# A change to a kernel

A Trainium2 kernel in Tile for eight cores. Each change is traced through the code before it is run; then its result is given, and at the end why.

## The inputs

From the reference program:

~~~python
D_MODEL = 2048
BATCH = 1
SEQ = 512
DEPTH = 1
D_MIX = D_MODEL
D_CONV = D_MIX // 2
CONV_WIDTH = 3
N_HEADS = 8
HEAD_DIM = 128
D_ATTN = N_HEADS * HEAD_DIM
N_KV_HEADS = 2
GQA_GROUP = N_HEADS // N_KV_HEADS
D_KV = N_KV_HEADS * HEAD_DIM
N_BRANCH = 3
CMP_LEN = 32
CMP_STRIDE = 16
CMP_HIDDEN = 256
SLC_LEN = 64
N_SLC = 16
WINDOW = 512
Q_BLOCK = 128
ROPE_THETA = 10000.0
D_FF = 4 * D_MODEL
EPS = 1e-6
FORCE_BONUS = 1e4
D_IN = 3 * D_CONV + D_ATTN + 2 * N_BRANCH * D_KV + N_BRANCH * N_HEADS
kernel_name = "hybrid_shortconv_nsa_adaln_block"
_drawn_inputs = setup_float32
def setup_float32(seed: int = 0) -> dict:
    key = jax.random.key(0)
    ks = jax.random.split(key, 24)
    f32 = jnp.float32
    def nrm(k, shape, s):
        return jax.random.normal(k, shape, f32) * s
    L = DEPTH
    return {
        "x": nrm(ks[0], (BATCH, SEQ, D_MODEL), 1.0),
        "c": nrm(ks[1], (BATCH, D_MODEL), 1.0),
        "w_ada": nrm(ks[2], (L, D_MODEL, 6 * D_MODEL), 0.5 * D_MODEL ** -0.5),
        "b_ada": nrm(ks[3], (L, 6 * D_MODEL), 0.02),
        "norm1_g": 1.0 + nrm(ks[4], (L, D_MODEL), 0.02),
        "w_in": nrm(ks[5], (L, D_MODEL, D_IN), D_MODEL ** -0.5),
        "conv_w": nrm(ks[6], (L, CONV_WIDTH, D_CONV), CONV_WIDTH ** -0.5),
        "conv_b": nrm(ks[7], (L, D_CONV), 0.02),
        "cmp_pe_k": nrm(ks[8], (L, CMP_LEN, HEAD_DIM), 0.1),
        "cmp_pe_v": nrm(ks[9], (L, CMP_LEN, HEAD_DIM), 0.1),
        "cmp_w1_k": nrm(ks[10], (L, CMP_LEN * HEAD_DIM, CMP_HIDDEN), (CMP_LEN * HEAD_DIM) ** -0.5),
        "cmp_w2_k": nrm(ks[11], (L, CMP_HIDDEN, HEAD_DIM), CMP_HIDDEN ** -0.5),
        "cmp_w1_v": nrm(ks[12], (L, CMP_LEN * HEAD_DIM, CMP_HIDDEN), (CMP_LEN * HEAD_DIM) ** -0.5),
        "cmp_w2_v": nrm(ks[13], (L, CMP_HIDDEN, HEAD_DIM), CMP_HIDDEN ** -0.5),
        "gnorm_conv_g": 1.0 + nrm(ks[14], (L, D_CONV), 0.02),
        "gnorm_attn_g": 1.0 + nrm(ks[15], (L, D_ATTN), 0.02),
        "w_out": nrm(ks[16], (L, D_MIX, D_MODEL), D_MIX ** -0.5),
        "norm2_g": 1.0 + nrm(ks[17], (L, D_MODEL), 0.02),
        "w_ff1": nrm(ks[18], (L, D_MODEL, D_FF), D_MODEL ** -0.5),
        "w_ff2": nrm(ks[19], (L, D_FF, D_MODEL), D_FF ** -0.5),
        "normf_g": 1.0 + nrm(ks[20], (D_MODEL,), 0.02),
    }
def setup_float32(seed=0):
    import zlib
    import numpy as np
    out = dict(_drawn_inputs(seed))
    spreads = {}
    factors = {'norm1_g': 7.133,
     'conv_b': 191.53,
     'cmp_pe_k': 8.0,
     'cmp_pe_v': 13.234,
     'gnorm_conv_g': 112.316,
     'gnorm_attn_g': 109.901,
     'norm2_g': 18.091,
     'normf_g': 24.011}
    for name, (base, spread) in spreads.items():
        noise = np.random.default_rng([zlib.crc32(name.encode()), seed]).standard_normal(out[name].shape)
        drawn = base * np.exp(spread * noise) if base else spread * noise
        out[name] = __import__('jax').numpy.asarray(drawn.astype(out[name].dtype))
    for name, factor in factors.items():
        out[name] = (out[name] * factor).astype(out[name].dtype)
    return out
def setup_inputs():
    return {k: jnp.asarray(v).astype(jnp.bfloat16) for k, v in setup_float32(0).items()}
~~~

## The kernel

This version passes the check below. Parts that the changes do not touch are left out, as marked.

~~~python
import numpy as np
import ml_dtypes
import concourse.bass as bass
from concourse import mybir
BF = mybir.dt.bfloat16
F32 = mybir.dt.float32
FP = mybir.dt.float16
ALU = mybir.AluOpType
ACT = mybir.ActivationFunctionType
AX = mybir.AxisListType
EPS = 1e-6
ALL = [list(range(8))]
EIGHT = ("core_a", "core_b", "hbm")
def input_shard_spec():
    return {
        "norm1_g": (None, EIGHT),
        "norm2_g": (None, EIGHT),
        "conv_w": (None, None, EIGHT),
        "conv_b": (None, EIGHT),
        "gnorm_conv_g": (None, EIGHT),
        "gnorm_attn_g": (None, EIGHT),
        "normf_g": (EIGHT,),
# ... lines 23 to 30 left out
def _tables():
# ... lines 32 to 41 left out
    for c in range(4):
        for n in range(31):
            cb[:, c, n] = np.where(16 * n + 31 <= c * 128 + p, 0.0, -1e9)
    tab = np.concatenate([cos, sin, rot, np.eye(128)], axis=1).astype(np.float16)
    msk = np.concatenate([causal, cb.reshape(128, 512), np.eye(128)], axis=1)
    return tab, msk.astype(ml_dtypes.bfloat16)
def kernel(tc, ins, outs):
    nc = tc.nc
    V, S, G, P, SP = nc.vector, nc.scalar, nc.gpsimd, nc.tensor, nc.sync
    out = outs[0]
    ET = mybir.EngineType
    tab_np, msk_np = _tables()
    d_tab = nc.inline_tensor(tab_np, name="tabs")
    d_msk = nc.inline_tensor(msk_np, name="masks")
    cc_np = np.zeros((8, 128, 2), np.float32)
    for r in range(8):
        e = 1.0 if [0, 0, 1, 1, 2, 3, 4, 5][r] % 2 == 0 else 0.0
        cc_np[r, :, 0] = e
        cc_np[r, :, 1] = 1.0 - e
    d_cc = nc.inline_tensor(cc_np, name="corec")
    pidA = S.partition_id()
    pidV = V.partition_id()
    chain = []
    def wload(o, i, depth=3):
        ins_ = SP.dma_start(out=o, in_=i)
        if len(chain) >= depth:
            tc.add_manual_dep(
                ins_.ins,
                chain[-depth].ins.name,
                mybir.DependencyInfo(mybir.DependencyClass.Sync, mybir.DependencyReason.DATA),
                reason="dma depth",
            )
        chain.append(ins_)
        return ins_
    pending = []
    def fill(ns):
        t = 0
        while pending and t < ns:
            try:
                t += next(pending[0])
            except StopIteration:
                pending.pop(0)
    def drain(gen):
        if gen in pending:
            while pending[0] is not gen:
                fill(1)
            while pending and pending[0] is gen:
                fill(1)
    with (
        tc.sbuf_pool(name="keep", bufs=1) as K,
        tc.psum_pool(name="ps", bufs=1) as PS,
        tc.manual_schedule(engines={ET.PE, ET.DVE, ET.Activation, ET.Pool}),
    ):
        def ps(tag, shape, dt=F32):
            n = {"mm": 2, "s": 3, "t": 2, "o": 1}[tag]
            return PS.tile(shape, dt, tag=tag, bufs=n, name="ps_" + tag)
        ident = K.tile([128, 128], BF, name="ident")
        idf = K.tile([128, 128], F32, name="idf")
        cc = K.tile([128, 2], F32, name="cc")
        mhalf = K.tile([128, 4], F32, name="mhalf")
        ones = K.tile([128, 1], BF, name="ones")
        wff1 = K.tile([128, 16, 1024], BF, name="wff1")
        vec = K.tile([128, 40], F32, name="vec")
        xo = K.tile([128, 4, 256], BF, name="xo")
        g12 = K.tile([128, 2, 256], BF, name="g12")
        nfB = K.tile([128, 256], F32, name="nfB")
        m2 = K.tile([128, 4], F32, name="m2")
        x1 = K.tile([128, 4, 256], F32, name="x1")
        e1 = K.tile([128, 8, 4], F32, name="e1")
        hb = K.tile([128, 4 * 8 * 259], BF, name="hb")
        hT = hb[:, 0:8192].bitcast(FP).rearrange("p (k t) -> p k t", k=16)
        h2T = hb[:].rearrange("p (c r f) -> p c r f", c=4, r=8)
        h2p = [K.tile([128, 259], BF, name=f"h2p{c}") for c in range(4)]
        x1b = [K.tile([128, 256], BF, name=f"x1b{c}") for c in range(4)]
        jk2 = K.tile([128, 256], BF, name="jk2")
        V.memset(mhalf[:], -0.5)
        V.memset(ones[:], 1.0)
        def rsq(o, ss, scale, tmp):
            V.tensor_scalar(out=tmp, in0=ss, scalar1=scale, scalar2=EPS, op0=ALU.mult, op1=ALU.add)
            G.tensor_tensor(out=o, in0=tmp, in1=mhalf[:, 0 : o.shape[-1]], op=ALU.pow)
        with tc.sbuf_pool(name="early", bufs=1) as E, tc.sbuf_pool(name="wk", bufs=2) as W:
            tab = E.tile([128, 1280], FP, name="tab")
            msk = E.tile([128, 640], BF, name="msk")
            cosT, sinT = tab[:, 0:512], tab[:, 512:1024]
            rotM, identF = tab[:, 1024:1152], tab[:, 1152:1280]
            causal = msk[:, 0:128]
            cmpb = msk[:, 128:640].rearrange("p (c n) -> p c n", c=4)
            ycA = E.tile([128, 8, 516], BF, name="ycA")
            yaA = [E.tile([128, 8, 129], BF, name=f"yaA{c}") for c in range(4)]
            wgA = E.tile([128, 8, 48], BF, name="wgA")
            kvA = E.tile([128, 8, 512], FP, name="kvA")
            hidA = E.tile([128, 8, 62], F32, name="hidA")
            ctx1 = tc.collective(
                replica_groups=ALL,
                shared_outs=[e1[:], wgA[:], kvA[:], hidA[:], ycA[:]]
                + [t[:] for t in yaA] + [hb[:]],
                sems=13,
            )
            cc1 = ctx1.__enter__()
            sem = list(cc1.sems)
            def ag(o, i, pat="R p f -> S p R f", a2a=False):
                s = sem.pop(0)
                kw = dict(rearrange=pat) if a2a else dict(repeat=pat)
                inc = cc1.remote_dma_broadcast_einops(o, i, remote_sem=s, **kw)
                cc1.wait_inc(s, inc, acquire=[o])
            crow = E.tile([16, 128], BF, name="crow")
            rows1 = E.tile([14, 128], BF, name="rows1")
            rows2 = E.tile([26, 128], BF, name="rows2")
            ada1 = E.tile([128, 16, 2, 256], BF, tag="b16", bufs=2, name="ada")
            x = E.tile([128, 4, 2048], BF, tag="b16", bufs=2, name="x")
            asrc = ins["w_ada"][0, :, :].rearrange("(k p) (j m) -> p k j m", p=128, j=6)
            S.dma_start(out=ident[:], in_=d_msk[:, 640:768])
            S.dma_start(out=crow[:], in_=ins["c"][0, :].rearrange("(k p) -> k p", p=128))
            warm = E.tile([128, 4], F32, name="warm")
            S.activation(warm[:], mhalf[:], ACT.Tanh)
            S.dma_start(out=rows1[12:14, :], in_=ins["norm1_g"][0, :].rearrange("(k p) -> k p", p=128))
            bsrc = ins["b_ada"][0, :].rearrange("(j s h m) -> h s j m", j=6, s=8, h=2)
            for h in range(2):
                S.dma_start(out=rows1[6 * h : 6 * h + 6, :], in_=bsrc[h, bass.ds(pidA, 1), :, :])
            def xload(c):
                wload(x[:, c, :], ins["x"][0, c * 128 : (c + 1) * 128, :])
            xload(0)
            pidS = SP.partition_id()
            xload(1)
            def ada_load(t, js):
                for kh in range(2):
                    for n, j in enumerate(js):
                        wload(
                            t[:, 8 * kh : 8 * kh + 8, n, :],
                            asrc[:, 8 * kh : 8 * kh + 8, j, bass.ds(pidS * 256, 256)],
                        )
            ada_load(ada1, [0, 1])
            for c in (2, 3):
                xload(c)
            wsrc = ins["w_in"][0, :, :].rearrange("(k p) n -> p k n", p=128)
            wkv = E.tile([128, 16, 256], BF, tag="w8", bufs=2, name="wkv")
            fsel = pidS // 2 + pidS // 5 + pidS // 7
            wkv_ = []
            for kh in range(2):
                wkv_ += [None]
                wkv_[kh] = wload(wkv[:, 8 * kh : 8 * kh + 8, :], wsrc[:, 8 * kh : 8 * kh + 8, bass.ds(4096 + fsel * 256, 256)])
            SP.dma_start(out=tab[:], in_=d_tab[:, :])
            SP.dma_start(out=cc[:], in_=d_cc[bass.ds(pidS, 1), :, :].rearrange("o p f -> (o p) f"))
            wgp = E.tile([128, 2, 24], BF, name="wgp")
            SP.dma_start(
                out=wgp[:],
                in_=ins["w_in"][0, bass.ds(pidS * 256, 256), 5632:5656].rearrange("(h p) n -> p h n", p=128),
            )
            wqc = [E.tile([128, 16, 128], BF, tag="wqc", bufs=4, name=f"wqc{n}") for n in range(4)]
            wload(wqc[0][:], wsrc[:, :, bass.ds(3072 + pidS * 128, 128)])
            isk = (pidS // 2) % 2 == 0
            isv = (pidS // 2) % 2 == 1
            def either(out_, k_, v_):
                a_ = SP.dma_start(out=out_, in_=k_, cond=isk)
                b_ = SP.dma_start(out=out_, in_=v_, cond=isv)
                tc.declare_no_dep(b_.ins, a_.ins, reason="only one of the two runs")
            either(rows2[8:24, :], ins["cmp_pe_k"][0, :, :], ins["cmp_pe_v"][0, :, :])
            cw1 = E.tile([128, 16, 256], BF, tag="w8", bufs=2, name="cw1")
            for kh in range(2):
                either(
                    cw1[:, 8 * kh : 8 * kh + 8, :],
                    *[
                        ins[nm][0, :, :].rearrange("(l p) n -> p l n", p=128)[:, 8 * kh : 8 * kh + 8, :]
                        for nm in ("cmp_w1_k", "cmp_w1_v")
                    ],
                )
            for n, off in ((1, 1024), (2, 2048)):
                for kh in range(2):
                    wload(
                        wqc[n][:, 8 * kh : 8 * kh + 8, :],
                        wsrc[:, 8 * kh : 8 * kh + 8, bass.ds(off + pidS * 128, 128)],
                    )
            SP.dma_start(out=msk[:], in_=d_msk[:, 0:640])
            wb_ = [
                wload(wqc[3][:, 8 * kh : 8 * kh + 8, :], wsrc[:, 8 * kh : 8 * kh + 8, bass.ds(pidS * 128, 128)])
                for kh in range(2)
            ]
            cw2 = E.tile([128, 2, 2, 128], BF, name="cw2")
            for n, nm in enumerate(("cmp_w2_k", "cmp_w2_v")):
                SP.dma_start(out=cw2[:, n, :, :], in_=ins[nm][0, :, :].rearrange("(t p) n -> p t n", p=128))
            ada2 = E.tile([128, 16, 2, 256], BF, tag="b16", bufs=2, name="ada2")
            ada_load(ada2, [2, 5])
            wout = E.tile([128, 16, 256], BF, tag="w8", bufs=2, name="wout")
            wosrc = ins["w_out"][0, :, :].rearrange("(k p) n -> p k n", p=128)
            for kh in range(2):
                wload(wout[:, 8 * kh : 8 * kh + 8, :], wosrc[:, 8 * kh : 8 * kh + 8, :])
            ada3 = E.tile([128, 16, 2, 256], BF, tag="b16", bufs=2, name="ada3")
            ada_load(ada3, [3, 4])
            f1src = ins["w_ff1"][0, :, :].rearrange("(k p) n -> p k n", p=128)
            for mp in range(4):
                for kh in range(2):
                    wload(
                        wff1[:, 8 * kh : 8 * kh + 8, 256 * mp : 256 * mp + 256],
                        f1src[:, 8 * kh : 8 * kh + 8, 256 * mp : 256 * mp + 256],
                        depth=2,
                    )
            def b_of(j):
                return vec[:, j : j + 7 : 6]
            def gemv(t, pg):
                for kt in range(16):
                    for n in range(2):
                        for h in range(2):
                            P.matmul(
                                pg[:, 2 * n + h : 2 * n + h + 1],
                                lhsT=t[:, kt, n, h * 128 : (h + 1) * 128], rhs=sc[:, kt : kt + 1],
                                start=(kt == 0 and n == 0 and h == 0), stop=(kt == 15 and n == 1 and h == 1),
                            )
                            yield 33
            def steps(g, n=1000):
                for _ in range(n):
                    if next(g, None) is None:
                        return
            rr = [W.tile([128, 1], F32, bufs=4, name="r") for _ in range(4)]
            jk = E.tile([128, 2048], BF, tag="jkz", name="jk")
            def xsq(c, na=1088):
                sa = W.tile([128, 1], F32, name="sa")
                sb = W.tile([128, 1], F32, name="sb")
                S.activation(jk[:, 0:na], x[:, c, 0:na], ACT.Square, accum_out=sa[:])
                V.scalar_tensor_tensor(
                    out=jk[:, na:2048], in0=x[:, c, na:2048], scalar=1.0, in1=x[:, c, na:2048],
                    op0=ALU.mult, op1=ALU.mult, accum_out=sb[:],
                )
                tmp = W.tile([128, 1], F32, name="tmp")
                V.tensor_scalar(out=tmp[:], in0=sb[:], scalar1=sa[:], scalar2=None, op0=ALU.add)
                rsq(rr[c][:], tmp[:], 1.0 / 2048, tmp[:])
            def xdg(c):
                dg = W.tile([128, 128], FP, name="dg")
                V.tensor_scalar(out=dg[:], in0=ident[:], scalar1=rr[c][:], scalar2=None, op0=ALU.mult)
                return dg
            def modulate(kt):
                R, h = kt // 2, kt % 2
                if kt % 4 == 3:
                    S.activation(
                        hT[:, kt, :], hT[:, kt, :], ACT.Identity, bias=e1[:, R, 2 + h : 3 + h],
                        scale=e1[:, R, h : h + 1],
                    )
                else:
                    V.tensor_scalar(
                        out=hT[:, kt, :], in0=hT[:, kt, :], scalar1=e1[:, R, h : h + 1],
                        scalar2=e1[:, R, 2 + h : 3 + h], op0=ALU.mult, op1=ALU.add,
                    )
            def xtrans(c, dg, then=None):
                for kq in range(4):
                    pt = ps("mm" if kq % 2 else "s", [128, 4, 128])
                    for k in range(4):
                        kt = 4 * kq + k
                        P.matmul(
                            pt[:, k, :], lhsT=x[:, c, kt * 128 : (kt + 1) * 128], rhs=dg[:],
                            start=True, stop=True,
                        )
                    dst = hT[:, 4 * kq : 4 * kq + 4, c * 128 : (c + 1) * 128]
                    if kq % 2 == 0:
                        S.copy(dst, pt[:])
                    else:
                        V.tensor_copy(dst, pt[:])
                    if then and kq:
                        for kt in range(4 * kq - 4, 4 * kq):
                            then(kt)
                if then:
                    for kt in range(12, 16):
                        then(kt)
            xsq(0)
            pc = ps("t", [128, 16], BF)
            P.transpose(pc[:], crow[:], ident[0:16, 0:16])
            cT = E.tile([128, 16], F32, name="cT")
            V.tensor_copy(cT[:], pc[:])
            th = E.tile([128, 16], F32, name="th")
            S.activation(th[:], cT[:], ACT.Tanh, scale=0.5)
            V.tensor_scalar(out=th[:], in0=th[:], scalar1=0.5, scalar2=0.5, op0=ALU.mult, op1=ALU.add)
            sc = E.tile([128, 16], FP, name="sc")
            V.tensor_tensor(out=sc[:], in0=th[:], in1=cT[:], op=ALU.mult)
            pv = ps("t", [128, 14], BF)
            P.transpose(pv[:], rows1[:], ident[0:14, 0:14])
            V.tensor_copy(vec[:, 0:14], pv[:])
            V.tensor_copy(idf[:], ident[:])
            xsq(1)
            pg = ps("t", [128, 4])
            e1p = E.tile([128, 4], F32, name="e1p")
            t1 = E.tile([128, 2], F32, name="t1")
            xtrans(0, xdg(0))
            ge1 = gemv(ada1, pg)
            steps(ge1, 32)
            S.dma_start(out=rows2[0:2, :], in_=ins["norm2_g"][0, :].rearrange("(k p) -> k p", p=128))
            S.dma_start(out=rows2[2:5, :], in_=ins["conv_w"][0, :, :])
            xtrans(1, xdg(1))
            steps(ge1)
            V.tensor_tensor(out=e1p[:, 2:4], in0=pg[:, 0:2], in1=b_of(0), op=ALU.add)
            V.tensor_tensor(out=t1[:], in0=pg[:, 2:4], in1=b_of(1), op=ALU.add)
            e1done = V.scalar_tensor_tensor(
                out=e1p[:, 0:2], in0=t1[:], scalar=1.0, in1=vec[:, 12:14], op0=ALU.add, op1=ALU.mult
            )
            tc.add_manual_dep(
                wkv_[0].ins, e1done.ins.name,
                mybir.DependencyInfo(mybir.DependencyClass.Sync, mybir.DependencyReason.DATA),
                reason="exchange first",
            )
            ag(e1[:], e1p[:])
            xsq(2)
            xsq(3)
            pwm = ps("o", [128, 512])
            for _ in range(7):
                P.matmul(pwm[:], lhsT=ident[:], rhs=x[:, 0, 0:512], start=True, stop=True)
            xtrans(2, xdg(2))
            xtrans(3, xdg(3), modulate)
            ag(wgA[:], wgp[:].rearrange("p h n -> p (h n)"))
            S.dma_start(out=rows2[5:6, :], in_=ins["conv_b"][:, :])
            S.dma_start(out=rows2[6:7, :], in_=ins["gnorm_conv_g"][:, :])
            S.dma_start(out=rows2[7:8, :], in_=ins["gnorm_attn_g"][:, :])
            S.dma_start(out=rows2[24:26, :], in_=ins["normf_g"][:].rearrange("(k p) -> k p", p=128))
            ckv = E.tile([128, 512], FP, tag="c1", name="ckv")
            skv = E.tile([128, 512], FP, tag="c2", name="skv")
            V.tensor_scalar(out=ckv[:], in0=cosT, scalar1=cc[:, 0:1], scalar2=cc[:, 1:2], op0=ALU.mult, op1=ALU.add)
            V.tensor_scalar(out=skv[:], in0=sinT, scalar1=cc[:, 0:1], scalar2=None, op0=ALU.mult)
            V.tensor_copy(xo[:], x[:, :, bass.ds(pidV * 256, 256)])
            def projg(w, pm):
                for kt in range(16):
                    P.matmul(pm[:], lhsT=w(kt), rhs=hT[:, kt, :], start=(kt == 0), stop=(kt == 15))
                    yield 263
            def rope1(pm, scale):
                u = W.tile([128, 512], FP, name="u")
                S.activation(u[:], pm[:], ACT.Copy, scale=scale)
                return u
            def rope2(u, co, si, dst):
                pr = ps("t", [128, 512])
                P.matmul(pr[:], lhsT=rotM, rhs=u[:], start=True, stop=True)
                a = W.tile([128, 512], FP, bufs=1, name="ra")
                b = W.tile([128, 512], FP, bufs=1, name="rb")
                V.tensor_tensor(out=a[:], in0=u[:], in1=co, op=ALU.mult)
                V.tensor_tensor(out=b[:], in0=pr[:], in1=si, op=ALU.mult)
                return V.tensor_tensor(out=dst, in0=a[:], in1=b[:], op=ALU.add)
            kvS = E.tile([128, 8, 512], FP, name="kvS")
            pm0 = ps("mm", [128, 512])
            steps(projg(lambda kt: wkv[:, kt, 0:128], pm0))
            u0 = rope1(pm0, 1.0)
            pm1 = ps("mm", [128, 512])
            g1_ = projg(lambda kt: wkv[:, kt, 128:256], pm1)
            steps(g1_, 5)
            rope2(u0, ckv[:], skv[:], kvS[:, 0, :])
            V.tensor_copy(kvS[:, 1:3, :], kvS[:, 0:1, :].to_broadcast([128, 2, 512]))
            G.tensor_copy(kvS[:, 3, :], kvS[:, 0, :])
            steps(g1_)
            u1_ = rope1(pm1, 1.0)
            pmq = ps("mm", [128, 512])
            gq = projg(lambda kt: wqc[0][:, kt, :], pmq)
            steps(gq, 2)
            rope2(u1_, ckv[:], skv[:], kvS[:, 4, :])
            V.tensor_copy(kvS[:, 5:7, :], kvS[:, 4:5, :].to_broadcast([128, 2, 512]))
            S.copy(kvS[:, 7, :], kvS[:, 4, :])
            ag(kvA[:], kvS[:], "R p S f -> S p R f", a2a=True)
            steps(gq)
            uq = rope1(pmq, 128.0 ** -0.5)
            Gt = E.tile([128, 2, 2, 128], FP, name="Gt")
            G.memset(Gt[:], 0.0)
            kvc = E.tile([128, 3, 512], FP, name="kvc")
            V.memset(kvc[:, 2, :], 0.0)
            for g in range(2):
                kvdone = V.tensor_copy(kvc[:, g, 0:496], kvS[:, 4 * g, bass.ds((pidV % 2) * 16, 496)])
            tc.add_manual_dep(
                wb_[0].ins, kvdone.ins.name,
                mybir.DependencyInfo(mybir.DependencyClass.Sync, mybir.DependencyReason.DATA),
                reason="exchange first",
            )
            pv2 = ps("t", [128, 26], BF)
            P.transpose(pv2[:], rows2[:], ident[0:26, 0:26])
            V.tensor_copy(vec[:, 14:40], pv2[:])
            V.tensor_copy(kvc[:, 2, 0:16], vec[:, 22:38])
            wg = E.tile([128, 16, 3], BF, name="wg")
            V.tensor_copy(wg[:], wgA[:].rearrange("p r (h n) -> p (r h) n", h=2)[:, :, bass.ds(pidV * 3, 3)])
            pgt = ps("t", [128, 4, 3])
            for c in range(4):
                for kt in range(16):
                    P.matmul(
                        pgt[:, c, :], lhsT=hT[:, kt, c * 128 : (c + 1) * 128], rhs=wg[:, kt, :],
                        start=(kt == 0), stop=(kt == 15),
                    )
            qT = E.tile([128, 512], FP, name="qT")
            rope2(uq, cosT, sinT, qT[:])
            gate = E.tile([128, 4, 3], F32, name="gate")
            S.activation(gate[:], pgt[:], ACT.Tanh, scale=0.5)
            V.tensor_scalar(out=gate[:], in0=gate[:], scalar1=0.5, scalar2=0.5, op0=ALU.mult, op1=ALU.add)
            vm = E.tile([128, 1], F32, name="vm")
            V.tensor_scalar(out=vm[:], in0=cmpb[:, 0, 0:1], scalar1=0.0, scalar2=None, op0=ALU.is_ge)
            V.tensor_tensor(out=gate[:, 0, 0:1], in0=gate[:, 0, 0:1], in1=vm[:], op=ALU.mult)
            hidS = E.tile([128, 8, 62], F32, name="hidS")
            phs = []
            for t in range(2):
# ... lines 428 to 435 left out
                pec = E.tile([128, 1], F32, name=f"pec{t}")
                V.tensor_copy(pec[:], ph[:, 62:63])
                for g in range(2):
                    V.tensor_scalar(
                        out=hidS[:, 4 * g : 4 * g + 4, 31 * t : 31 * t + 31],
                        in0=ph[:, 31 * g : 31 * g + 31].unsqueeze(1).to_broadcast([128, 4, 31]),
                        scalar1=pec[:], scalar2=None, op0=ALU.add,
                    )
            ag(hidA[:], hidS[:], "R p S f -> S p R f", a2a=True)
            ycp = E.tile([128, 516], BF, name="ycp")
            cv = {}
            def conv():
                pm = ps("mm", [128, 512])
                yield from projg(lambda kt: wqc[1][:, kt, :], pm)
                cv["uc"] = E.tile([128, 512], BF, tag="c1", name="ucs")
                S.copy(cv["uc"][:], pm[:])
                pm = ps("mm", [128, 512])
                yield from projg(lambda kt: wqc[2][:, kt, :], pm)
                cv["h"] = pm
                pm = ps("mm", [128, 512])
                yield from projg(lambda kt: wqc[3][:, kt, :], pm)
                cv["b"] = pm
            def conv1():
                vpad = E.tile([128, 514], BF, tag="c2", name="vpad")
                G.memset(vpad[:, 0:2], 0.0)
                V.tensor_tensor(out=vpad[:, 2:514], in0=cv["h"][:], in1=cv["uc"][:], op=ALU.mult)
                z = E.tile([128, 512], F32, tag="jkz", name="z")
                S.activation(z[:], vpad[:, 2:514], ACT.Identity, bias=vec[:, 19:20], scale=vec[:, 18:19])
                cv["z"], cv["v"] = z, vpad
            def conv2():
                z, vpad = cv["z"], cv["v"]
                for k in (1, 0):
                    V.scalar_tensor_tensor(
                        out=z[:], in0=vpad[:, k : k + 512], scalar=vec[:, 16 + k : 17 + k], in1=z[:],
                        op0=ALU.mult, op1=ALU.add,
                    )
            def conv3():
                z = cv["z"]
                V.tensor_tensor(out=z[:], in0=cv["b"][:], in1=z[:], op=ALU.mult)
                ysq = E.tile([128, 512], BF, tag="c1", name="ysq")
                S.activation(ysq[:], z[:], ACT.Square)
                V.tensor_scalar(out=ycp[:, 0:512], in0=z[:], scalar1=vec[:, 20:21], scalar2=None, op0=ALU.mult)
                conv.ysq = ysq
            def conv_end():
                pq = ps("t", [128, 4])
                for c in range(4):
                    P.matmul(
                        pq[:, c : c + 1], lhsT=conv.ysq[:, c * 128 : (c + 1) * 128], rhs=ones[:],
                        start=True, stop=True,
                    )
                V.tensor_copy(ycp[:, 512:516], pq[:])
                ag(ycA[:], ycp[:])
            def mod_g():
                cv["pg"] = ps("t", [128, 4])
                yield from gemv(ada2, cv["pg"])
            gcol = E.tile([128, 6], FP, name="gcol")
            def mod_g1():
                pg = cv["pg"]
                V.tensor_tensor(out=gcol[:, 0:2], in0=pg[:, 0:2], in1=b_of(2), op=ALU.add)
                V.tensor_tensor(out=gcol[:, 2:4], in0=pg[:, 2:4], in1=b_of(5), op=ALU.add)
                V.tensor_copy(gcol[:, 4:6], vec[:, 38:40])
            def mod_g2():
                for n in range(3):
                    pb = ps("t", [128, 256])
                    for h in range(2):
                        P.matmul(
                            pb[:, h * 128 : (h + 1) * 128],
                            lhsT=gcol[:, 2 * n + h : 2 * n + h + 1].to_broadcast([128, 128]), rhs=identF,
                            start=True, stop=True,
                        )
                    S.copy(g12[:, n, :] if n < 2 else nfB[:], pb[:])
            def fold1(kh):
                V.tensor_tensor(
                    out=wout[:, 4 * kh : 4 * kh + 4, :], in0=wout[:, 4 * kh : 4 * kh + 4, :],
                    in1=g12[:, 0:1, :].to_broadcast([128, 4, 256]), op=ALU.mult,
                )
            def mod_n2():
                pg = ps("t", [128, 4])
                yield from gemv(ada3, pg)
                V.tensor_tensor(out=m2[:, 2:4], in0=pg[:, 0:2], in1=b_of(3), op=ALU.add)
                t2 = E.tile([128, 2], F32, name="t2")
                V.tensor_tensor(out=t2[:], in0=pg[:, 2:4], in1=b_of(4), op=ALU.add)
                V.scalar_tensor_tensor(
                    out=m2[:, 0:2], in0=t2[:], scalar=1.0, in1=vec[:, 14:16], op0=ALU.add, op1=ALU.mult
                )
            g_conv, g_mg, g_n2 = conv(), mod_g(), mod_n2()
            pending += [g_conv]
            kcT = E.tile([128, 128], FP, name="kcT")
            vcm = E.tile([128, 128], FP, name="vcm")
            def gelu():
                hx = E.tile([128, 2, 62], F32, name="hx")
                ha = E.tile([128, 2, 62], F32, name="ha")
                V.tensor_tensor(out=hx[:], in0=hidA[:, 0:4:2, :], in1=hidA[:, 1:4:2, :], op=ALU.add)
                V.tensor_tensor(out=ha[:], in0=hx[:], in1=hx[:], op=ALU.mult)
                V.scalar_tensor_tensor(
                    out=ha[:], in0=ha[:], scalar=1.0 / 0.044715, in1=hx[:], op0=ALU.add, op1=ALU.mult
                )
                S.activation(ha[:], ha[:], ACT.Tanh, scale=0.7978845608028654 * 0.044715)
                return hx, ha
            def gelu2(hx, ha):
                V.scalar_tensor_tensor(
                    out=Gt[:, :, :, 0:31], in0=ha[:].rearrange("p k (t j) -> p k t j", t=2), scalar=1.0,
                    in1=hx[:].rearrange("p k (t j) -> p k t j", t=2), op0=ALU.add, op1=ALU.mult,
                )
            def cmp2():
                pk = ps("t", [128, 2, 128])
                for t in range(2):
                    P.matmul(pk[:, 0, :], lhsT=cw2[:, 0, t, :], rhs=Gt[:, 0, t, :], start=(t == 0), stop=(t == 1))
                for t in range(2):
                    P.matmul(pk[:, 1, :], lhsT=Gt[:, 1, t, :], rhs=cw2[:, 1, t, :], start=(t == 0), stop=(t == 1))
                S.activation(kcT[:], pk[:, 0, :], ACT.Copy, scale=0.5)
                S.activation(vcm[:], pk[:, 1, :], ACT.Copy, scale=0.5)
            kT = {1: kvA[:, 4, :], 2: kvA[:, 6, :]}
            vN = {}
            for b, sl in ((1, 5), (2, 7)):
                vN[b] = E.tile([128, 4, 128], FP, name=f"vN{b}")
            def vtrans():
                for b, sl in ((1, 5), (2, 7)):
                    pt = ps("t", [128, 4, 128], FP)
                    for kb in range(4):
                        P.transpose(pt[:, kb, :], kvA[:, sl, kb * 128 : (kb + 1) * 128], identF)
                    S.copy(vN[b][:], pt[:])
            st = [dict() for _ in range(4)]
            ptc = E.tile([128, 4, 128], BF, name="ptc")
            def a_s(c):
# ... lines 561 to 563 left out
                d["nm"] = W.tile([128, 2], F32, name="nm")
                d["rs"] = W.tile([128, 2], F32, name="rs")
                d["p"] = {}
                for b in (1, 2):
# ... lines 568 to 573 left out
                    pb = W.tile([128, n], BF, tag=f"pb{b}", name=f"pb{b}")
# ... lines 575 to 578 left out
            def a_d(c):
                d = st[c]
                V.reciprocal(d["rs"][:], d["rs"][:])
                V.tensor_tensor(out=d["rs"][:], in0=d["rs"][:], in1=gate[:, c, 1:3], op=ALU.mult)
                d["dg"] = {}
                for b in (1, 2):
                    dg = W.tile([128, 128], BF, tag="dgw", bufs=4, name="dgw")
                    V.tensor_scalar(
                        out=dg[:], in0=ident[:], scalar1=d["rs"][:, b - 1 : b], scalar2=None, op0=ALU.mult
                    )
                    d["dg"][b] = dg
            def a_t(c):
                d = st[c]
                d["pt"] = {}
                for b in (1, 2):
# ... lines 594 to 599 left out
                    pts = E.tile([128, (c + 1) * 128], BF, name=f"pts{c}{b}")
# ... lines 601 to 606 left out
            def x_s():
# ... lines 608 to 613 left out
                nm = E.tile([128, 4], F32, name="nmc")
                rs = E.tile([128, 4], F32, name="rsc")
                V.tensor_reduce(out=nm[:], in_=sp[:], axis=AX.X, op=ALU.max, negate=True)
                pc_ = E.tile([128, 4, 128], BF, name="pcmp")
# ... lines 618 to 622 left out
            def x_d():
                rs = cm["rs"]
                V.reciprocal(rs[:], rs[:])
                V.tensor_tensor(out=rs[:], in0=rs[:], in1=gate[:, :, 0], op=ALU.mult)
                cm["dg"] = []
                for c in range(4):
                    dg = W.tile([128, 128], BF, tag="dgc", bufs=4, name="dgc")
                    V.tensor_scalar(out=dg[:], in0=ident[:], scalar1=rs[:, c : c + 1], scalar2=None, op0=ALU.mult)
                    cm["dg"].append(dg)
            def x_t():
                pt = ps("t", [128, 4, 128])
                for c in range(4):
                    P.matmul(pt[:, c, :], lhsT=cm["p"][:, c, :], rhs=cm["dg"][c][:], start=True, stop=True)
                S.copy(ptc[:], pt[:])
            def a_o(c):
# ... lines 638 to 646 left out
                d["yap"] = W.tile([128, 129], BF, bufs=4, name="yap")
                d["sq"] = W.tile([128, 128], BF, bufs=4, name="sq")
                S.activation(d["sq"][:], po[:], ACT.Square)
                S.activation(d["yap"][:, 0:128], po[:], ACT.Copy, scale=vec[:, 21:22])
            def a_q(c):
                d = st[c]
                pq = ps("o", [128, 1])
                P.matmul(pq[:], lhsT=d["sq"][:], rhs=ones[:], start=True, stop=True)
                V.tensor_copy(d["yap"][:, 128:129], pq[:])
                ag(yaA[c][:], d["yap"][:])
# ... lines 657 to 704 left out
            rc = E.tile([128, 4], F32, name="rc")
            sc4 = E.tile([128, 4], F32, name="sc4")
            tc4 = E.tile([128, 4], F32, name="tc4")
            def r2_of(hf):
                s2 = K.tile([128, 2], F32, name=f"s2{hf}")
                r2 = K.tile([128, 2], F32, name=f"r2{hf}")
                V.tensor_reduce(
                    out=s2[:], in_=h2T[:, 2 * hf : 2 * hf + 2, :, 258], axis=AX.X, op=ALU.add
                )
                rsq(r2[:], s2[:], 1.0 / 2048, s2[:])
                return r2
            def o_c(c):
                pw = ps("mm" if c < 2 else "s", [128, 2, 256])
# ... lines 718 to 742 left out
            def o_x(c):
                d = st[c]
                V.scalar_tensor_tensor(
                    out=x1[:, c, :], in0=d["pw"][:, 1, :], scalar=ra[:, c : c + 1], in1=d["u1"],
                    op0=ALU.mult, op1=ALU.add,
                )
            def o_t(c):
                px = ps("t", [128, 2, 128], BF)
                for h in range(2):
                    P.transpose(px[:, h, :], x1b[c][:, h * 128 : (h + 1) * 128], ident[:])
                V.tensor_scalar(
                    out=h2p[c][:, 0:128], in0=px[:, 0, :], scalar1=m2[:, 0:1], scalar2=None, op0=ALU.mult,
                )
                S.activation(h2p[c][:, 129:257], px[:, 1, :], ACT.Copy, scale=m2[:, 1:2])
                ag(h2T[:, c, :, :], h2p[c][:])
            ra = E.tile([128, 4], F32, name="ra1")
            sa4 = E.tile([128, 4], F32, name="sa4")
            ta4 = E.tile([128, 4], F32, name="ta4")
# ... lines 761 to 764 left out
            def ra_of(c):
                V.tensor_reduce(
                    out=sa4[:, c : c + 1], in_=yaA[c][:, :, 128:129].rearrange("p r c -> p c r"),
                    axis=AX.X, op=ALU.add,
                )
                rsq(ra[:, c : c + 1], sa4[:, c : c + 1], 1.0 / 1024, ta4[:, c : c + 1])
# ... lines 771 to 791 left out
        with tc.sbuf_pool(name="late", bufs=1) as L, tc.sbuf_pool(name="wk2", bufs=2) as W:
            wff2 = L.tile([128, 64, 256], BF, name="wff2")
# ... lines 794 to 796 left out
            aT = [L.tile([128, 8, 8, 256], BF, name=f"aT{h}") for h in range(2)]
            fA = [L.tile([128, 8, 257], BF, name=f"fA{c}") for c in range(4)]
            r2B = L.tile([128, 4, 128], F32, name="r2B")
            shw = L.tile([128, 8], F32, name="shw")
            with tc.collective(
                replica_groups=ALL, shared_outs=[t[:] for t in aT] + [t[:] for t in fA], sems=12
            ) as cc1:
                sem = list(cc1.sems)
                def ag2(o, i, pat):
                    s = sem.pop(0)
                    inc = cc1.remote_dma_broadcast_einops(o, i, remote_sem=s, repeat=pat)
                    cc1.wait_inc(s, inc, acquire=[o])
                def r2_bc(hf, r2):
                    pr = ps("t", [128, 2, 128])
                    for c in range(2):
                        P.matmul(
                            pr[:, c, :], lhsT=r2[:, c : c + 1].to_broadcast([128, 128]), rhs=idf[:],
                            start=True, stop=True,
                        )
                    S.copy(r2B[:, 2 * hf : 2 * hf + 2, :], pr[:])
                def f1(hf, m):
                    w = 129 if hf == 0 else 128
                    pf = ps("mm", [128, 2, w])
                    for kt in range(16):
                        R, h = kt // 2, kt % 2
                        P.matmul(
                            pf[:], lhsT=wff1[:, kt, m * 128 : (m + 1) * 128],
                            rhs=h2T[:, 2 * hf : 2 * hf + 2, R, 129 * h : 129 * h + w],
                            start=(kt == 0), stop=(kt == 15),
                        )
                    return pf
                def f1e(hf, m, pf, dst):
                    if hf == 0:
                        V.tensor_copy(shw[:, m : m + 1], pf[:, 0, 128:129])
                    t = W.tile([128, 2, 128], F32, name="t")
                    V.tensor_tensor(
                        out=t[:], in0=pf[:, :, 0:128], in1=r2B[:, 2 * hf : 2 * hf + 2, :], op=ALU.mult
                    )
                    rl = W.tile([128, 256], F32, name="rl")
                    S.activation(rl[:], t[:].rearrange("p a b -> p (a b)"), ACT.Relu, bias=shw[:, m : m + 1])
                    V.tensor_tensor(out=dst, in0=rl[:], in1=rl[:], op=ALU.mult)
                fold = iter(range(16))
                def fold2():
                    q = next(fold, None)
                    if q is not None:
                        V.tensor_tensor(
                            out=wff2[:, 4 * q : 4 * q + 4, :], in0=wff2[:, 4 * q : 4 * q + 4, :],
                            in1=g12[:, 1:2, :].to_broadcast([128, 4, 256]), op=ALU.mult,
                        )
                for hf in range(2):
                    for mp in range(4):
                        ap_ = W.tile([128, 2, 256], BF, tag="ap", bufs=3, name="ap")
# ... lines 849 to 864 left out
                for c in range(4):
                    hf, off = c // 2, (c % 2) * 128
                    pf = ps("mm", [128, 256])
# ... lines 868 to 873 left out
                    tt = W.tile([128, 256], F32, name="tt")
                    V.tensor_tensor(out=tt[:], in0=pf[:], in1=x1[:, c, :], op=ALU.add)
                    fp = W.tile([128, 257], BF, name="fp")
                    jk3 = W.tile([128, 256], BF, name="jk3")
# ... lines 878 to 881 left out
                    sf = W.tile([128, 1], F32, name="sf")
                    rf = W.tile([128, 1], F32, name="rf")
# ... lines 884 to 888 left out
                    for q in range(2):
                        fo = W.tile([128, 4, 256], BF, bufs=4, name="fo")
# ... lines 891 to 899 left out
~~~

## The check

Each version is built for the chip and then run in the instruction-level simulator with its race detector on. The run must end, and the outputs must be finite and agree with the reference within bounds. A version can fail by a data race, a semaphore race, a deadlock, NaN or inf, wrong values, a read of memory that it has not written, or a refusal by the build. The simulator fills memory that was never written with NaN and refuses most reads of bytes that still belong to an earlier tile. Tile gives a tile its slot at its first write; tiles of one tag take their slots in the order in which the code first writes them, while other ready work may be reordered; a deadlock over slots is found when the kernel is built.

## Change 1, to the kernel above

~~~diff
--- before.py
+++ after.py
@@ -133,9 +133,9 @@
             hidA = E.tile([128, 8, 62], F32, name="hidA")
             ctx1 = tc.collective(
                 replica_groups=ALL,
-                shared_outs=[e1[:], wgA[:], kvA[:], hidA[:], ycA[:]]
+                shared_outs=[wff1[:], e1[:], wgA[:], kvA[:], hidA[:], ycA[:]]
                 + [t[:] for t in yaA] + [hb[:]],
-                sems=13,
+                sems=15,
             )
             cc1 = ctx1.__enter__()
             sem = list(cc1.sems)
@@ -148,7 +148,12 @@
             rows1 = E.tile([14, 128], BF, name="rows1")
             rows2 = E.tile([26, 128], BF, name="rows2")
             ada1 = E.tile([128, 16, 2, 256], BF, tag="b16", bufs=2, name="ada")
-            x = E.tile([128, 4, 2048], BF, tag="b16", bufs=2, name="x")
+            xs = E.tile([128, 2, 512], BF, name="xs")
+            xnS = E.tile([128, 2, 512], FP, name="xnS")
+            xnA = wff1[:, 0:8, :].rearrange("p a b -> p (a b)").bitcast(FP).rearrange(
+                "p (q r f) -> p q r f", q=2, r=8
+            )
+            pairF = E.tile([128, 128], F32, name="pairF")
             asrc = ins["w_ada"][0, :, :].rearrange("(k p) (j m) -> p k j m", p=128, j=6)
             S.dma_start(out=ident[:], in_=d_msk[:, 640:768])
             S.dma_start(out=crow[:], in_=ins["c"][0, :].rearrange("(k p) -> k p", p=128))
@@ -158,11 +163,13 @@
             bsrc = ins["b_ada"][0, :].rearrange("(j s h m) -> h s j m", j=6, s=8, h=2)
             for h in range(2):
                 S.dma_start(out=rows1[6 * h : 6 * h + 6, :], in_=bsrc[h, bass.ds(pidA, 1), :, :])
-            def xload(c):
-                wload(x[:, c, :], ins["x"][0, c * 128 : (c + 1) * 128, :])
-            xload(0)
+            SP.dma_start(out=tab[:], in_=d_tab[:, :])
             pidS = SP.partition_id()
-            xload(1)
+            for h in range(2):
+                SP.dma_start(
+                    out=xs[64 * h : 64 * h + 64, :, :],
+                    in_=ins["x"][0, bass.ds(pidS * 64, 64), :].rearrange("t (q h c) -> h t q c", q=2, h=2)[h],
+                )
             def ada_load(t, js):
                 for kh in range(2):
                     for n, j in enumerate(js):
@@ -171,8 +178,6 @@
                             asrc[:, 8 * kh : 8 * kh + 8, j, bass.ds(pidS * 256, 256)],
                         )
             ada_load(ada1, [0, 1])
-            for c in (2, 3):
-                xload(c)
             wsrc = ins["w_in"][0, :, :].rearrange("(k p) n -> p k n", p=128)
             wkv = E.tile([128, 16, 256], BF, tag="w8", bufs=2, name="wkv")
             fsel = pidS // 2 + pidS // 5 + pidS // 7
@@ -180,7 +185,6 @@
             for kh in range(2):
                 wkv_ += [None]
                 wkv_[kh] = wload(wkv[:, 8 * kh : 8 * kh + 8, :], wsrc[:, 8 * kh : 8 * kh + 8, bass.ds(4096 + fsel * 256, 256)])
-            SP.dma_start(out=tab[:], in_=d_tab[:, :])
             SP.dma_start(out=cc[:], in_=d_cc[bass.ds(pidS, 1), :, :].rearrange("o p f -> (o p) f"))
             wgp = E.tile([128, 2, 24], BF, name="wgp")
             SP.dma_start(
@@ -195,6 +199,9 @@
                 a_ = SP.dma_start(out=out_, in_=k_, cond=isk)
                 b_ = SP.dma_start(out=out_, in_=v_, cond=isv)
                 tc.declare_no_dep(b_.ins, a_.ins, reason="only one of the two runs")
+            SP.dma_start(
+                out=xo[:], in_=ins["x"][0, :, bass.ds(pidS * 256, 256)].rearrange("(c p) m -> p c m", p=128)
+            )
             either(rows2[8:24, :], ins["cmp_pe_k"][0, :, :], ins["cmp_pe_v"][0, :, :])
             cw1 = E.tile([128, 16, 256], BF, tag="w8", bufs=2, name="cw1")
             for kh in range(2):
@@ -251,56 +258,28 @@
                 for _ in range(n):
                     if next(g, None) is None:
                         return
-            rr = [W.tile([128, 1], F32, bufs=4, name="r") for _ in range(4)]
-            jk = E.tile([128, 2048], BF, tag="jkz", name="jk")
-            def xsq(c, na=1088):
-                sa = W.tile([128, 1], F32, name="sa")
-                sb = W.tile([128, 1], F32, name="sb")
-                S.activation(jk[:, 0:na], x[:, c, 0:na], ACT.Square, accum_out=sa[:])
-                V.scalar_tensor_tensor(
-                    out=jk[:, na:2048], in0=x[:, c, na:2048], scalar=1.0, in1=x[:, c, na:2048],
-                    op0=ALU.mult, op1=ALU.mult, accum_out=sb[:],
-                )
-                tmp = W.tile([128, 1], F32, name="tmp")
-                V.tensor_scalar(out=tmp[:], in0=sb[:], scalar1=sa[:], scalar2=None, op0=ALU.add)
-                rsq(rr[c][:], tmp[:], 1.0 / 2048, tmp[:])
-            def xdg(c):
-                dg = W.tile([128, 128], FP, name="dg")
-                V.tensor_scalar(out=dg[:], in0=ident[:], scalar1=rr[c][:], scalar2=None, op0=ALU.mult)
-                return dg
+            jk = E.tile([128, 2, 512], BF, tag="jkz", name="jk")
+            sab = E.tile([128, 2], F32, name="sab")
+            rr = E.tile([128, 1], F32, name="rr")
+            tmp1 = E.tile([128, 1], F32, name="tmp1")
+            V.memset(pairF[:], 0.0)
+            for a in range(2):
+                for b in range(2):
+                    V.tensor_copy(pairF[64 * a : 64 * a + 64, 64 * b : 64 * b + 64], ident[64 * a : 64 * a + 64, 64 * a : 64 * a + 64])
             def modulate(kt):
                 R, h = kt // 2, kt % 2
+                j = (kt % 4) * 128 + ((kt // 4) % 2) * 64
+                src = xnA[:, kt // 8, :, j : j + 64]
+                dst = hT[:, kt, :].rearrange("p (r t) -> p r t", r=8)
                 if kt % 4 == 3:
                     S.activation(
-                        hT[:, kt, :], hT[:, kt, :], ACT.Identity, bias=e1[:, R, 2 + h : 3 + h],
-                        scale=e1[:, R, h : h + 1],
+                        dst, src, ACT.Identity, bias=e1[:, R, 2 + h : 3 + h], scale=e1[:, R, h : h + 1]
                     )
                 else:
                     V.tensor_scalar(
-                        out=hT[:, kt, :], in0=hT[:, kt, :], scalar1=e1[:, R, h : h + 1],
+                        out=dst, in0=src, scalar1=e1[:, R, h : h + 1],
                         scalar2=e1[:, R, 2 + h : 3 + h], op0=ALU.mult, op1=ALU.add,
                     )
-            def xtrans(c, dg, then=None):
-                for kq in range(4):
-                    pt = ps("mm" if kq % 2 else "s", [128, 4, 128])
-                    for k in range(4):
-                        kt = 4 * kq + k
-                        P.matmul(
-                            pt[:, k, :], lhsT=x[:, c, kt * 128 : (kt + 1) * 128], rhs=dg[:],
-                            start=True, stop=True,
-                        )
-                    dst = hT[:, 4 * kq : 4 * kq + 4, c * 128 : (c + 1) * 128]
-                    if kq % 2 == 0:
-                        S.copy(dst, pt[:])
-                    else:
-                        V.tensor_copy(dst, pt[:])
-                    if then and kq:
-                        for kt in range(4 * kq - 4, 4 * kq):
-                            then(kt)
-                if then:
-                    for kt in range(12, 16):
-                        then(kt)
-            xsq(0)
             pc = ps("t", [128, 16], BF)
             P.transpose(pc[:], crow[:], ident[0:16, 0:16])
             cT = E.tile([128, 16], F32, name="cT")
@@ -310,20 +289,35 @@
             V.tensor_scalar(out=th[:], in0=th[:], scalar1=0.5, scalar2=0.5, op0=ALU.mult, op1=ALU.add)
             sc = E.tile([128, 16], FP, name="sc")
             V.tensor_tensor(out=sc[:], in0=th[:], in1=cT[:], op=ALU.mult)
+            S.activation(jk[:, 0, :], xs[:, 0, :], ACT.Square, accum_out=sab[:, 0:1])
+            V.scalar_tensor_tensor(
+                out=jk[:, 1, :], in0=xs[:, 1, :], scalar=1.0, in1=xs[:, 1, :],
+                op0=ALU.mult, op1=ALU.mult, accum_out=sab[:, 1:2],
+            )
+            pss = ps("t", [128, 1])
+            for n in range(2):
+                P.matmul(pss[:], lhsT=pairF[:], rhs=sab[:, n : n + 1], start=(n == 0), stop=(n == 1))
+            rsq(rr[:], pss[:], 1.0 / 2048, tmp1[:])
+            dg = E.tile([128, 128], FP, name="dg")
+            V.tensor_scalar(out=dg[:], in0=ident[:], scalar1=rr[:], scalar2=None, op0=ALU.mult)
+            for q in range(2):
+                pt = ps("mm", [128, 4, 128])
+                for k in range(4):
+                    P.matmul(
+                        pt[:, k, :], lhsT=xs[:, q, k * 128 : (k + 1) * 128], rhs=dg[:], start=True, stop=True
+                    )
+                (S.copy, V.tensor_copy)[q](xnS[:, q, :], pt[:].rearrange("p k t -> p (k t)"))
+            ag(xnA[:, 0, :, :], xnS[:, 0, :])
             pv = ps("t", [128, 14], BF)
             P.transpose(pv[:], rows1[:], ident[0:14, 0:14])
             V.tensor_copy(vec[:, 0:14], pv[:])
-            V.tensor_copy(idf[:], ident[:])
-            xsq(1)
             pg = ps("t", [128, 4])
             e1p = E.tile([128, 4], F32, name="e1p")
             t1 = E.tile([128, 2], F32, name="t1")
-            xtrans(0, xdg(0))
             ge1 = gemv(ada1, pg)
             steps(ge1, 32)
             S.dma_start(out=rows2[0:2, :], in_=ins["norm2_g"][0, :].rearrange("(k p) -> k p", p=128))
             S.dma_start(out=rows2[2:5, :], in_=ins["conv_w"][0, :, :])
-            xtrans(1, xdg(1))
             steps(ge1)
             V.tensor_tensor(out=e1p[:, 2:4], in0=pg[:, 0:2], in1=b_of(0), op=ALU.add)
             V.tensor_tensor(out=t1[:], in0=pg[:, 2:4], in1=b_of(1), op=ALU.add)
@@ -331,18 +325,18 @@
                 out=e1p[:, 0:2], in0=t1[:], scalar=1.0, in1=vec[:, 12:14], op0=ALU.add, op1=ALU.mult
             )
             tc.add_manual_dep(
-                wkv_[0].ins, e1done.ins.name,
+                wkv_[1].ins, e1done.ins.name,
                 mybir.DependencyInfo(mybir.DependencyClass.Sync, mybir.DependencyReason.DATA),
                 reason="exchange first",
             )
             ag(e1[:], e1p[:])
-            xsq(2)
-            xsq(3)
+            ag(xnA[:, 1, :, :], xnS[:, 1, :])
+            V.tensor_copy(idf[:], ident[:])
             pwm = ps("o", [128, 512])
             for _ in range(7):
-                P.matmul(pwm[:], lhsT=ident[:], rhs=x[:, 0, 0:512], start=True, stop=True)
-            xtrans(2, xdg(2))
-            xtrans(3, xdg(3), modulate)
+                P.matmul(pwm[:], lhsT=identF, rhs=tab[:, 0:512], start=True, stop=True)
+            for kt in range(16):
+                modulate(kt)
             ag(wgA[:], wgp[:].rearrange("p h n -> p (h n)"))
             S.dma_start(out=rows2[5:6, :], in_=ins["conv_b"][:, :])
             S.dma_start(out=rows2[6:7, :], in_=ins["gnorm_conv_g"][:, :])
@@ -352,9 +346,8 @@
             skv = E.tile([128, 512], FP, tag="c2", name="skv")
             V.tensor_scalar(out=ckv[:], in0=cosT, scalar1=cc[:, 0:1], scalar2=cc[:, 1:2], op0=ALU.mult, op1=ALU.add)
             V.tensor_scalar(out=skv[:], in0=sinT, scalar1=cc[:, 0:1], scalar2=None, op0=ALU.mult)
-            V.tensor_copy(xo[:], x[:, :, bass.ds(pidV * 256, 256)])
-            def projg(w, pm):
-                for kt in range(16):
+            def projg(w, pm, k0=0, k1=16):
+                for kt in range(k0, k1):
                     P.matmul(pm[:], lhsT=w(kt), rhs=hT[:, kt, :], start=(kt == 0), stop=(kt == 15))
                     yield 263
             def rope1(pm, scale):
@@ -371,11 +364,14 @@
                 return V.tensor_tensor(out=dst, in0=a[:], in1=b[:], op=ALU.add)
             kvS = E.tile([128, 8, 512], FP, name="kvS")
             pm0 = ps("mm", [128, 512])
-            steps(projg(lambda kt: wkv[:, kt, 0:128], pm0))
+            pm1 = ps("mm", [128, 512])
+            for k in range(2):
+                steps(projg(lambda kt: wkv[:, kt, 0:128], pm0, 8 * k, 8 * k + 8))
+                g1_ = projg(lambda kt: wkv[:, kt, 128:256], pm1, 8 * k, 8 * k + 8)
+                steps(g1_, 8 if k == 0 else 4)
             u0 = rope1(pm0, 1.0)
-            pm1 = ps("mm", [128, 512])
-            g1_ = projg(lambda kt: wkv[:, kt, 128:256], pm1)
-            steps(g1_, 5)
+            wg = E.tile([128, 16, 3], BF, name="wg")
+            V.tensor_copy(wg[:], wgA[:].rearrange("p r (h n) -> p (r h) n", h=2)[:, :, bass.ds(pidV * 3, 3)])
             rope2(u0, ckv[:], skv[:], kvS[:, 0, :])
             V.tensor_copy(kvS[:, 1:3, :], kvS[:, 0:1, :].to_broadcast([128, 2, 512]))
             G.tensor_copy(kvS[:, 3, :], kvS[:, 0, :])
@@ -405,8 +401,6 @@
             P.transpose(pv2[:], rows2[:], ident[0:26, 0:26])
             V.tensor_copy(vec[:, 14:40], pv2[:])
             V.tensor_copy(kvc[:, 2, 0:16], vec[:, 22:38])
-            wg = E.tile([128, 16, 3], BF, name="wg")
-            V.tensor_copy(wg[:], wgA[:].rearrange("p r (h n) -> p (r h) n", h=2)[:, :, bass.ds(pidV * 3, 3)])
             pgt = ps("t", [128, 4, 3])
             for c in range(4):
                 for kt in range(16):
~~~

### Trace

1. Hunks in diff order.
 - `shared_outs` gains `wff1[:]`; `sems` goes from 13 to 15.
 - `x` (tag `b16`) is removed. `xs`, `xnS`, `pairF` are added, and `xnA` is a view of `wff1[:, 0:8, :]`.
 - `xload` is removed; the `tab` load moves up; `xs` is loaded in two halves of 64 partitions; `xo` gets its own DMA.
 - `xsq`, `xdg`, `xtrans` are removed. `modulate` reads `xnA` and writes `hT`.
 - A pair sum through `pairF` in a PSUM `t` tile, two `mm` transposes and two new `ag` calls are added.
 - The manual dependency on `e1done` moves from `wkv_[0]` to `wkv_[1]`.
 - `pwm` reads `tab`; `projg` gets `k0, k1`; `pm0` and `pm1` interleave; `wg` moves up.

2. Semaphores. Does 15 match the calls? `ag` pops one per call, and the diff adds exactly two, `ag(xnA[:, 0, :, :], xnS[:, 0, :])` and `ag(xnA[:, 1, :, :], xnS[:, 1, :])`, removing none. 13 + 2 = 15 closes this.

3. Indices of the x path. `"t (q h c) -> h t q c"` with q=2, h=2 gives c=512, so partition 64h+t of `xs[:, q, :]` holds feature 1024q+512h+c of token t. The transpose of block k puts feature 1024q+512h+128k+p at partition p, free position 128k+64h+t.
 - `modulate` uses `kt // 8` as q, `(kt % 4) * 128` as k and `((kt // 4) % 2) * 64` as h.
 - kt=0 gives q=0, j=0. kt=6 gives q=0, j=320 (k=2, h=1). kt=15 gives q=1, j=448.
 - Feature 128kt+p equals 1024q+512h+128k+p each time. The destination `(r t)` with r=8, t=64 is token 64r+t. The mapping is right.

4. The row sum. Does each token get both halves? `pairF[64a+i, 64b+i]` is 1 for a, b in 0, 1, because each source is the diagonal block of `ident`. The two accumulating matmuls add `sab[:, 0:1]` and `sab[:, 1:2]`, so both partitions 64h+t receive the whole sum over 2048 features. The operands are fp32 on both sides. `rsq` reads `pss` on VectorE, which may read PSUM, and GpSimd only sees `tmp1` and `mhalf` in SBUF. This is sound.

5. Size of the view. `wff1[:, 0:8, :]` is 8·1024 BF elements, 16384 bytes per partition; as FP it is 8192 = 2·8·512. It fits exactly, and `xnA[:, 0]` covers k rows 0 to 3 while `xnA[:, 1]` covers rows 4 to 7.

6. Who else writes those bytes? The unchanged loop does: `wload(wff1[:, 8 * kh : 8 * kh + 8, 256 * mp : 256 * mp + 256], ..., depth=2)`. With kh=0 and mp=0..3 it covers all of `wff1[:, 0:8, :]`. The hunks leave this loop where it was, right after `ada_load(ada3, [3, 4])`. That is before `def b_of`, and therefore before either `ag(xnA...)` and before `modulate` in the order of the code.
 - Tile derives RAW, WAR and WAW from the order of the code. So the acquire of `xnA` (`cc1.wait_inc(s, inc, acquire=[o])`) follows the weight loads as a second write of the same bytes, and the reads in `modulate` come after both.
 - The apparent intent is the reverse: exchange first, weights later. Nothing printed gives that order.

7. Can the weight loads finish before `modulate`? The `wload` chain near the end is wout0, wout1, a0, a1, a2, a3 (the four `ada3` loads), then w0 (mp=0, kh=0).
 - w0 has depth 2, so it waits on a2.
 - a2 has depth 3, so it waits on wout1.
 - wout0 and wout1 write `wout`, tag `w8`, `bufs=2`. Its first writes in order are `wkv`, `cw1`, `wout`, so `wout` needs one of the first two tiles released.

8. Who releases `wkv`? Its readers are `projg(lambda kt: wkv[:, kt, 0:128], ...)` and the `128:256` one. They multiply by `hT[:, kt, :]`, which `modulate` writes.
 - `cw1` gives no other way out. Its readers are partly left out, but the loop that holds them comes after `pgt`, which itself reads `hT` on the PE. PE is under `manual_schedule`, so that work stands behind those matmuls.
 - So wout1 cannot start before all `wkv` matmuls, or work later than them on the PE, have run.

9. Closing the loop: `modulate(0)` reads `xnA[:, 0, :, 0:64]`, which waits for the acquire and for the earlier writes of those bytes, w0 among them; w0 waits on a2; a2 on wout1; wout1 on the release of a `w8` slot; that release on the `wkv` projections; those on `hT` from `modulate`. The cycle has no exit.
 - Could the acquire hide the earlier load? An acquire that writes `o` itself has a WAW edge to the loads, so the path only becomes one step longer.
 - In the old code `modulate` touched only `hT` and `e1`, neither of which lies in `wff1`, so no edge ran from the projections back to the `wff1` loads.

10. If the overlap were not tracked, what then? The loads would be unordered against the peers' writes, or the exchange would land last and `f1` would multiply by normalised x in rows kt 0 to 7. That is a race or wrong values. It is second to the cycle, since the tile views share one tensor.

11. Remaining places.
 - `b16` now holds `ada1`, `ada2`, `ada3` in two slots; `ada3` waits for `gemv(ada1)`, which needs no later load.
 - `wkv_[1]` waits on `e1done`, which depends on `ada1`, `sc` and `rows1` only, so no second cycle arises there.
 - The `mm` tiles go `pt`, `pt`, `pm0`, `pm1`, `pmq`: `pmq` reuses `pm0` after `rope1`, which stands ahead of it in the code.
 - `projg` keeps `start` at kt 0 and `stop` at kt 15, with `pm0` and `pm1` as separate tiles. PSUM bits are cleared per bank, as the Trainium skill's PSUM page states, so separate banks keep the interleaved groups apart.
 - `wg` reads `wgA` after its `ag`. `pwm` reads `tab`, loaded early.

12. Weighing. The index work, the pair sum and the semaphore count hold. The fault is that `xnA` borrows bytes whose weight loads stand earlier in the code and wait, through the `w8` slot of `wout`, on work that needs `xnA`. This holds on every schedule and is met before any value could be compared. The forecast is a deadlock, most likely reported when the kernel is built.

Verdict before the run: it deadlocks (chance of passing: 5 in 100).

### Result

The version deadlocked.

~~~text
concourse.bass_interp.DeadlockException: Deadlock detected!
Core 0, ins I-197, InstDMACopy from kernel.py::66 deadlocked waiting for instruction I-463, InstTensorCopy from kernel.py::394 to complete in instruction I-197
Core 0, ins I-198, InstDMACopy from kernel.py::66 deadlocked waiting for instruction I-197, InstDMACopy from kernel.py::66 to start in instruction I-198
Core 0, ins I-203, InstDMACopy from kernel.py::66 deadlocked waiting for instruction I-198, InstDMACopy from kernel.py::66 to start in instruction I-203
Core 0, ins I-208, InstDMACopy from kernel.py::66 deadlocked waiting for instruction I-204, InstDMACopy from kernels/tile_own_6b55
~~~

## Trying a fix

Steps 6 and 9 found the cycle. The message enters it through `wb_[0]`: I-197 waits for I-463, `kvdone` at line 394, and I-198 and I-203 stand behind; the fourth line is cut. Repair: place the `wff1` loads after `modulate`, keeping the borrowed buffer and exchange.

~~~diff
--- before.py
+++ after.py
@@ -236,11 +236,4 @@
             ada_load(ada3, [3, 4])
             f1src = ins["w_ff1"][0, :, :].rearrange("(k p) n -> p k n", p=128)
-            for mp in range(4):
-                for kh in range(2):
-                    wload(
-                        wff1[:, 8 * kh : 8 * kh + 8, 256 * mp : 256 * mp + 256],
-                        f1src[:, 8 * kh : 8 * kh + 8, 256 * mp : 256 * mp + 256],
-                        depth=2,
-                    )
             def b_of(j):
                 return vec[:, j : j + 7 : 6]
@@ -338,4 +331,11 @@
             for kt in range(16):
                 modulate(kt)
+            for mp in range(4):
+                for kh in range(2):
+                    wload(
+                        wff1[:, 8 * kh : 8 * kh + 8, 256 * mp : 256 * mp + 256],
+                        f1src[:, 8 * kh : 8 * kh + 8, 256 * mp : 256 * mp + 256],
+                        depth=2,
+                    )
             ag(wgA[:], wgp[:].rearrange("p h n -> p (h n)"))
             S.dma_start(out=rows2[5:6, :], in_=ins["conv_b"][:, :])
~~~

The acquire and the reads in `modulate` no longer follow any weight load, so no edge leads from them to the `wload` chain's tail. The loads then wait for the exchange and those reads, and `f1` reads weights. The chain order, 15 semaphores and space stay the same. The main risk is a second fault in the exchange or in `wg`'s earlier copy that the deadlock hid; the printed code shows none. Chance of passing: 82 in 100.

The patched version passed the check.

The run confirms that the cycle is gone once the `wff1` loads follow `modulate`; the patched version was not run on a chip. The patch cures the fault and keeps the exchange and the borrowed buffer. It gives up having these loads stand before the exchange in the code. The try says that the loads then wait for the exchange and the reads; by their bytes this holds for the kh=0 loads. The kh=1 loads do not touch `xnA`; their chain leads to one another and to the last `ada3` load, and from there back to the first `ada2` load, which the message shows behind `wb_[0]`. Moving only the kh=0 loads was not tried.

## Why change 1 failed

By the language's rule, Tile orders accesses to the same bytes as the code writes them. A read through the view `xnA` therefore follows every `wff1` load of the same bytes written above it, here kh=0 loads, and the wait for the exchange's count comes on top of that order without replacing it. Before the change `modulate` used only `hT` and `e1`, so no edge ran from the loads at the end of the chain to the projections.

The first kh=0 load leads back through the third `ada3` load, the second `wout` load and the third `ada2` load to `wb_[1]`. The message shows I-198 waiting for I-197, which is `wb_[0]`, to start, and `wb_[0]` waiting for `kvdone`. `kvdone` reads `kvS`, which the projections fill from `hT`, and `hT` comes from `modulate`.

On a chip. The build stops while the instructions are being ordered, so no program exists and nothing reaches a chip.

The trace in hindsight. Steps 6 and 9 decided it: the loads precede the exchange in the code, and the projections need `modulate`. The trace closed the cycle through the `w8` slot of `wout`; the message starts instead at the dependency of `wb_[0]` on `kvdone`, which no step examined, though step 11 checked its twin `wkv_[1]`. The `w8` path also holds if the left-out readers of `cw1` are matmuls in that loop, but no run shows it.

Step 4 is false in "GpSimd only sees `tmp1` and `mhalf`": it also writes `rr`, likewise in SBUF. In step 6 `wait_inc` executes nothing; `modulate` follows the loads also by its own read of their bytes. Step 11 is too narrow in saying that `e1done` depends on `ada1`, `sc` and `rows1` only: VectorE is under `manual_schedule`, and its work on `xs` stands ahead of `e1done`; the `xs` loads come earlier still, so no cycle follows.

Recounted, 15 semaphores, 16384 bytes, j=320 and j=448 stand. Step 10's race or wrong values was conditional on an untracked overlap. The patched version keeps the overlap and passed with the loads written after the reads, so the run showed neither.

To carry over. When an exchange buffer is laid over a weight tile, find where that tile's loads stand in the code: if they come before the exchange, follow every wait in front of them, manual dependencies included, to see whether one needs the exchanged data.
